# A change to a kernel

A Trainium2 kernel in raw Bass. Each change is traced through the code before it is run; then its result is given, and at the end why.

## The inputs

From the reference program:

~~~python
D_MODEL = 1024
BATCH = 1
SEQ = 512
DEPTH = 2
CHUNK = 64
N_EVEN = (DEPTH + 1) // 2
N_ODD = DEPTH // 2
LRU_WIDTH = 512
LRU_BLOCKS = 8
LRU_BLOCK = LRU_WIDTH // LRU_BLOCKS
LRU_CONV = 4
LRU_C = 8.0
SB_HEADS = 8
SB_HEAD_DIM = 64
SB_WIDTH = SB_HEADS * SB_HEAD_DIM
SB_QBLOCK = 128
EVEN_IN = 2 * LRU_WIDTH + 3 * SB_WIDTH
EVEN_MIX = LRU_WIDTH + SB_WIDTH
SW_HEADS = 16
SW_KV_HEADS = 4
SW_GROUPS = SW_HEADS // SW_KV_HEADS
SW_HEAD_DIM = 64
SW_WINDOW = 128
SW_WINDOW_CHUNKS = SW_WINDOW // CHUNK
ODD_IN = (SW_HEADS + 2 * SW_KV_HEADS) * SW_HEAD_DIM
ROPE_THETA = 10000.0
D_FF = 2816
FFN_CONV = 3
RMS_EPS = 1e-6
kernel_name = "hybrid_rglru_stickbreak_swa_convffn"
~~~

The reference program's inputs, by name, type and shape:

~~~text
x: float32 [1, 512, 1024]
positions: int32 [1, 512]
even_w_in: float32 [1, 1024, 2560]
even_conv_w: float32 [1, 4, 512]
even_conv_b: float32 [1, 512]
lru_w_a: float32 [1, 8, 64, 64]
lru_b_a: float32 [1, 8, 64]
lru_w_x: float32 [1, 8, 64, 64]
lru_b_x: float32 [1, 8, 64]
lru_lambda: float32 [1, 512]
even_w_out: float32 [1, 1024, 1024]
odd_w_qkv: float32 [1, 1024, 1536]
odd_sinks: float32 [1, 16]
odd_w_o: float32 [1, 1024, 1024]
ffn_w_up: float32 [2, 1024, 5632]
ffn_conv_w: float32 [2, 3, 5632]
ffn_conv_b: float32 [2, 5632]
ffn_w_down: float32 [2, 2816, 1024]
norm_mix_pre: float32 [2, 1024]
norm_mix_post: float32 [2, 1024]
norm_ffn_pre: float32 [2, 1024]
norm_ffn_post: float32 [2, 1024]
~~~

## The kernel

This version passes the check below. Parts that the changes do not touch are left out, as marked.

~~~python
from contextlib import ExitStack
import numpy as np
import concourse.bass as bass
from concourse import mybir
F32 = mybir.dt.float32
F32R = mybir.dt.float32r
BF16 = mybir.dt.bfloat16
I32 = mybir.dt.int32
ALU = mybir.AluOpType
ACT = mybir.ActivationFunctionType
AX = mybir.AxisListType
P = 128
T = 512
D = 1024
DT = D // P
TT = T // P
LRU = 512
LT = LRU // P
HD = 64
SB_HEADS = 8
F = 2816
FT = F // P
CHUNK = 64
NCH = T // CHUNK
KV = 4
EPS = 1e-6
SCALE = HD ** -0.5
MASKED = -1e30
RING = 3
UK = 8
DOWN_K = [(0, 8), (8, 16), (16, FT)]
N_IN, N_OUT, N_UP, N_DOWN, N_QKV = 10, 4, FT, 4 * len(DOWN_K), 6
U_IN = 0
U_OUT = [N_IN, 0]
U_UP = [U_OUT[0] + N_OUT, 0]
U_DOWN = [U_UP[0] + N_UP, 0]
U_QKV = U_DOWN[0] + N_DOWN
U_OUT[1] = U_QKV + N_QKV
U_UP[1] = U_OUT[1] + N_OUT
U_DOWN[1] = U_UP[1] + N_UP
N_UNITS = U_DOWN[1] + N_DOWN
G_SHIFT = N_DOWN - 4
N_SUMS = DT - 3
V_CONV = 64
V_CONVB, V_BA, V_BX, V_LAM = V_CONV + 16, V_CONV + 20, V_CONV + 24, V_CONV + 28
V_ROWS0 = V_LAM + 4
V_ROWSF = 4 * 2 * FT
def group_of(u):
    shift = 0
    for layer in range(2):
        if u >= U_DOWN[layer] + N_DOWN:
            shift += G_SHIFT
        elif u >= U_DOWN[layer]:
            return U_DOWN[layer] - shift + (u - U_DOWN[layer]) // len(DOWN_K)
    return u - shift
G_QKV = group_of(U_QKV)
def evacuated(g):
    return g + 1 if g < G_QKV else g + 1 - N_QKV
def dmas_of(u):
    for layer in range(2):
        if U_UP[layer] <= u < U_DOWN[layer]:
            return 2
    return 1
def loaded_at(u):
    return 16 * sum(dmas_of(v) for v in range(u % RING, u + 1, RING) if v >= 2)
def build(nc, io, out):
    es = ExitStack()
    sem_names = {}
    def sem(name):
        sem_names[name] = es.enter_context(nc.semaphore(name))
        return sem_names[name]
    base = (nc.sbuf_base + 31) // 32 * 32
    where = [base]
    def at(name, shape, dt, offset):
        return nc.alloc_sbuf_tensor_at(name, shape, dt, offset=offset)
    def size(shape, dt):
        n = 2 if dt == BF16 else 4
        for s in shape[1:]:
            n *= s
        return (n + 31) // 32 * 32
    def place(name, shape, dt):
        t = at(name, shape, dt, where[0])
        where[0] += size(shape, dt)
        return t
# ... lines 85 to 105 left out
    rcol = place("rcol", [P, TT], F32)
    sink = place("sink", [P, 8], F32)
    sink_row = place("sink_row", [P, 16], F32)
    rbc = place("rbc", [P, T], F32)
    cos_t = place("cos_t", [P, T], F32)
    sin_t = place("sin_t", [P, T], F32)
# ... lines 112 to 123 left out
    class big:
        at_ = big0
    def inbig(name, shape, dt):
        t = at(name, shape, dt, big.at_)
        big.at_ += size(shape, dt)
        assert big.at_ <= where[0], name
        return t
# ... lines 131 to 138 left out
    big.at_ = big0
# ... lines 140 to 150 left out
    gr = inbig("gr", [P, LT, T], F32)
    lru_r = inbig("lru_r", [P, LT, T], F32)
    lru_i = inbig("lru_i", [P, LT, T], F32)
    big.at_ = att0
    SPAN = sum(T - P * j for j in range(TT))
    OFF = [0, T, 2 * T, T + (T - P)]
    z_s = [inbig(f"z_s{b}", [P, SPAN], F32) for b in range(3)]
    sp_lo = [at(f"sp_lo{b}", [P, SPAN], F32R, big.at_ + b * SPAN * 4) for b in range(2)]
    sp = [inbig(f"sp{b}", [P, SPAN], F32) for b in range(2)]
    sp_hi = [inbig("sp_hi0", [P, SPAN], F32R), at("sp_hi1", [P, SPAN], F32R, tmp0)]
    big.at_ = mix0
    qr = inbig("qr", [P, KV, NCH, 2, CHUNK], F32)
    kr = inbig("kr", [P, KV, T], F32)
    v1 = inbig("v1", [P, TT, KV * HD], F32)
    v1s = inbig("v1s", [P, TT, KV * HD], F32)
    rp = [inbig(f"rp{b}", [P, T], F32) for b in range(2)]
    rsw = [inbig(f"rsw{b}", [P, T], F32) for b in range(2)]
    prob = [inbig(f"prob{b}", [P, 8, P], F32) for b in range(2)]
    probT = [inbig(f"probT{b}", [P, 8, P], F32) for b in range(2)]
    out_s = at("out_s", [P, TT, D], F32, big0)
    ps = es.enter_context(nc.psum_tensor("ps", [P, 8 * T], F32))
    def bank(b, n=1):
        return ps[:, T * b:T * (b + n)]
    def group_banks(g):
        return 6 if g == N_IN - 1 else 2 * (g % 3)
    const_in, vec_in, pos_in, gates_in, sink_in = (sem(n) for n in (
        "const_in", "vec_in", "pos_in", "gates_in", "sink_in"))
    x_loaded = [sem(f"x_loaded{q}") for q in range(4)]
    first_in = [sem(f"first_in{n}") for n in range(8)]
    first_hi, first_lo, pregain_in = sem("first_hi"), sem("first_lo"), sem("pregain_in")
    w_loaded = [sem(f"w_loaded{s}") for s in range(RING)]
    w_hi_done, w_lo_done, unit_done, group_evac = (sem(n) for n in (
        "w_hi_done", "w_lo_done", "unit_done", "group_evac"))
    zeroed, consts_cast, vec_mm, vec_done, xt_mm, xt_copied = (sem(n) for n in (
        "zeroed", "consts_cast", "vec_mm", "vec_done", "xt_mm", "xt_copied"))
    hx_hi_done, hx_ready, post_t, x_new, m_copied = (sem(n) for n in (
        "hx_hi_done", "hx_ready", "post_t", "x_new", "m_copied"))
    sq_done, sum_done, ms_mm, std_done, rcol_done, diag_done, bc_mm, rbc_done = (sem(n) for n in (
        "sq_done", "sum_done", "ms_mm", "std_done", "rcol_done", "diag_done", "bc_mm", "rbc_done"))
    setup_v, setup_a = sem("setup_v"), sem("setup_a")
    xc_center, xc_tap, gate_mm, gate_act, lru_act, lru_dve = (sem(n) for n in (
        "xc_center", "xc_tap", "gate_mm", "gate_act", "lru_act", "lru_dve"))
    y_hi_done, y_ready = sem("y_hi_done"), sem("y_ready")
    z_mm, z_copied, abs_done, exp_done, ln_done, sp_done, sp_hi_done, sp_lo_done = (sem(n) for n in (
        "z_mm", "z_copied", "abs_done", "exp_done", "ln_done", "sp_done", "sp_hi_done", "sp_lo_done"))
    cum_mm, t_done, w_done, av_mm = (sem(n) for n in ("cum_mm", "t_done", "w_done", "av_mm"))
    scaled, center, tapped, gelu_done, prod_done, g_hi_done, g_ready = (sem(n) for n in (
        "scaled", "center", "tapped", "gelu_done", "prod_done", "g_hi_done", "g_ready"))
    rope_sw = [sem(f"rope_swapped{b}") for b in range(2)]
    rope_raw, rope_mul, rope_done, v_shift, v_raw = (sem(n) for n in (
        "rope_raw", "rope_mul", "rope_done", "v_shift", "v_raw"))
    k_copied = sem("k_copied")
    s_mm, smax_done, negm_done, p_done, ex_done, sw_step, pn_done, pt_mm, pt_copied, o_mm = (sem(n) for n in (
        "s_mm", "smax_done", "negm_done", "p_done", "ex_done", "sw_step", "pn_done", "pt_mm", "pt_copied", "o_mm"))
    out_mm, out_copied, stored = sem("out_mm"), sem("out_copied"), sem("stored")
    PHASES = [U_IN, U_OUT[0], U_UP[0], U_DOWN[0], U_QKV, U_OUT[1], U_UP[1], U_DOWN[1]]
    FFN_TAPS = V_ROWS0
    def ffn_vec(layer, what, j):
        return FFN_TAPS + V_ROWSF * layer + 2 * FT * what + j
    def gain(which, layer, i):
        c = 16 * which + 8 * layer + i
        return vec[:, c:c + 1]
    def col(c):
        return vec[:, bass.ds(c, 1)] if not isinstance(c, int) else vec[:, c:c + 1]
    def tile_(t, i):
        return t[:, bass.ds(i, 1), :].rearrange("p a t -> p (a t)") if not isinstance(i, int) else t[:, i, :]
    def sw_banks(c):
        return 2 * (1 - c % 2)
    def split_at(layer, u):
        return {0: u + 3, 1: u + 3, 2: None}.get(u - U_UP[layer], u + 2)
    block = es.enter_context(nc.Block())
    def first_piece(n):
        return n % 2, slice(2 * (n // 2), 2 * (n // 2) + 2)
    def piece_signal(n, early, done):
        return done if n >= 6 else early
    def piece_wait(engine, n, early, done):
        if n >= 6:
            engine.wait_ge(done, n - 5)
        else:
            engine.wait_ge(early, n + 1)
    def swap_halves(queue, i, b):
        queue.wait_ge(rope_raw, 2 * i + b + 1)
        for a in range(4):
            c = a ^ 1
            queue.dma_start(rsw[b][32 * a:32 * a + 32, :], rp[b][32 * c:32 * c + 32, :]).then_inc(rope_sw[b], 16)
    @block.sync
    def _(sp_):
        def slot_free(u, i=None, per=0):
            if i is not None:
                sp_.wait_ge(unit_done, i * per + (u - RING + 1))
            elif u >= RING:
                sp_.wait_ge(unit_done, u - RING + 1)
        def load(u, src, dst=None):
            s = u % RING
            sp_.dma_start(w_raw[s][:] if dst is None else dst, src).then_inc(w_loaded[s], 16)
        def cols(w, c0, n=2 * P):
            c = slice(c0, c0 + n) if isinstance(c0, int) else bass.ds(c0, n)
            return w[:, c].rearrange("(k p) n -> p k n", p=P)
        def whole(s, k=UK):
            return w_raw[s][:, 0:k].rearrange("p k b n -> p k (b n)")
        def load_cols(u, w, c0):
            slot_free(u)
            load(u, cols(w, c0), whole(u % RING))
        w_in, w_qkv = io["even_w_in"][0], io["odd_w_qkv"][0]
# ... lines 255 to 284 left out
        sp_.dma_start(sink_row[:], io["odd_sinks"][0:1, :].broadcast_to([P, 16])).then_inc(sink_in, 16)
        sp_.wait_ge(zeroed, 1)
        for g, name in enumerate(("lru_w_a", "lru_w_x")):
            wv = io[name][0].rearrange("(i a) c d -> a c i d", a=2)
            for a in range(2):
                sp_.dma_start(gate_w[64 * a:64 * a + 64, g, :, 64 * a:64 * a + 64], wv[a]).then_inc(gates_in, 16)
        for u in range(3, N_IN):
            load_cols(u, w_in, order[u])
        for layer in range(2):
            if layer == 1:
                for j, c0 in enumerate((D, 0, 256)):
                    load_cols(U_QKV + j, w_qkv, c0)
                def swap(i):
                    swap_halves(sp_, i, 0)
                load_cols(U_QKV + 3, w_qkv, 512)
                swap(0)
                load_cols(U_QKV + 4, w_qkv, 768)
                swap(1)
                load_cols(U_QKV + 5, w_qkv, D + KV * HD)
                swap(2)
                sp_.wait_ge(rope_done, 4)
                for kv in range(KV):
                    a, b = 64 * (kv % 2), 64 * (1 - kv % 2)
                    sp_.dma_start(kr[b:b + 64, kv, :], kr[a:a + 64, kv, :]).then_inc(k_copied, 16)
                for i in range(3, 5):
                    load_cols(U_OUT[layer] + i - 3, io["odd_w_o"][0], 256 * (i - 3))
                    swap(i)
                sp_.wait_ge(v_raw, 4)
                sp_.dma_start(v1s[0:64, 1:TT, :], v1[64:128, 0:TT - 1, :]).then_inc(v_shift, 16)
                sp_.dma_start(v1s[64:128, 1:TT, :], v1[0:64, 1:TT, :]).then_inc(v_shift, 16)
            w_o = (io["even_w_out"], io["odd_w_o"])[layer][0]
            for j in range(2 * layer, N_OUT):
                load_cols(U_OUT[layer] + j, w_o, 256 * j)
            w_up = io["ffn_w_up"][layer]
            def load_up(u, j, i=None):
                slot_free(u, i, RING)
                for b in range(2):
                    load(u, cols(w_up, j * P + F * b, P), w_raw[u % RING][:, :, b, :])
# ... lines 323 to 342 left out
    def _(pool):
        pool.memset(gate_w[:], 0.0).then_inc(zeroed, 1)
        for n in range(8):
            for i in range(1, N_SUMS + 1):
                pool.wait_ge(sq_done, DT * n + i + 1)
                if i == 1:
                    if n:
                        pool.wait_ge(ms_mm, n)
                    ins = pool.tensor_tensor(sumsq[:], sq[0][:], sq[1][:], ALU.add)
                else:
                    pool.wait_ge(sum_done, N_SUMS * n + i - 1)
                    ins = pool.tensor_tensor(sumsq[:], sumsq[:], sq[i % 2][:], ALU.add)
                ins.then_inc(sum_done, 1)
    @block.scalar
    def _(act):
        def split_hi(u, k=UK, i=None, per=RING, cnt=0):
            s = u % RING
            at_ = loaded_at(u)
            act.wait_ge(w_loaded[s], at_ if i is None else i * cnt + at_)
            act.activation(w_hi[s][:, 0:k], w_raw[s][:, 0:k], ACT.Copy).then_inc(w_hi_done, 1)
        def square(n, i, src):
            if i >= 2:
                act.wait_ge(sum_done, N_SUMS * n + max(1, i - 2))
            elif n:
                act.wait_ge(ms_mm, n)
            act.activation(sq[i % 2][:], src, ACT.Square).then_inc(sq_done, 1)
        def root(n):
            act.wait_ge(ms_mm, n + 1)
            act.activation(std[:], bank(7)[:, 0:TT], ACT.Sqrt, scale=1.0 / D, bias=eps).then_inc(std_done, 1)
        eps = narrow[:, 9, 0:1]
        def first_split_hi(n):
            u, ks = first_piece(n)
            act.wait_ge(first_in[n], 16)
            act.activation(w_hi[u][:, ks], w_raw[u][:, ks], ACT.Copy).then_inc(piece_signal(n, first_hi, w_hi_done), 1)
        for i in range(DT):
            if i == 0:
                act.wait_ge(vec_done, 1)
            act.wait_ge(xt_copied, i + 1)
            act.activation(hx_hi[:, i, :], x[:, i, :], ACT.Identity, scale=gain(0, 0, i)).then_inc(hx_hi_done, 1)
            if i % 2 == 0:
                first_split_hi(i)
# ... lines 384 to 387 left out
        act.wait_ge(setup_v, 1)
        act.activation(narrow[:, 1, 0:LT], narrow[:, 0, 0:LT], ACT.Exp, scale=-1.0).then_inc(setup_a, 1)
        def sines():
            act.wait_ge(setup_v, 2)
            act.activation(sin_t[:], ang[:], ACT.Sin).then_inc(setup_a, 1)
            act.activation(cos_t[:], angc[:], ACT.Sin).then_inc(setup_a, 1)
        def sb_softplus(h):
            b = h % 2
            act.wait_ge(z_copied, h + 1)
            if h >= 2:
                act.wait_ge(cum_mm, h - 1)
            act.activation(sp[b][:], z_s[h % 3][:], ACT.Abs).then_inc(abs_done, 1)
            act.wait_ge(abs_done, h + 1)
            act.activation(sp[b][:], sp[b][:], ACT.Exp, scale=-1.0).then_inc(exp_done, 1)
            act.wait_ge(exp_done, h + 1)
            act.activation(sp[b][:], sp[b][:], ACT.Ln, bias=1.0).then_inc(ln_done, 1)
        def sb_weights(h):
            act.wait_ge(t_done, h + 1)
            act.activation(z_s[h % 3][:], z_s[h % 3][:], ACT.Exp).then_inc(w_done, 1)
        def sb_out(ti):
            act.wait_ge(av_mm, 2 * ti + 2)
            act.activation(y_hi[:, LT + ti, :], bank(6 + ti % 2), ACT.Copy).then_inc(y_hi_done, 1)
        def sb_hi(h):
            act.wait_ge(sp_done, h + 1)
            act.activation(sp_hi[h % 2][:], sp[h % 2][:], ACT.Copy).then_inc(sp_hi_done, 1)
        act.wait_ge(vec_done, 2)
        for u in range(N_IN):
# ... lines 415 to 430 left out
            if u == 5:
                act.wait_ge(setup_v, 3)
                act.wait_ge(gate_act, 2 * LT)
                for t in range(LT):
                    act.activation(lru_a[:, t, :], lru_r[:, t, :], ACT.Exp, scale=nlam[:, t:t + 1]).then_inc(lru_act, 1)
                for t in range(LT):
                    act.activation(lru_th[:, t, :], lru_r[:, t, :], ACT.Tanh, scale=plam[:, t:t + 1]).then_inc(lru_act, 1)
            if u == 6:
                act.wait_ge(lru_dve, 3)
# ... lines 440 to 460 left out
        def boundary(bi, n, which, layer, u):
            root(n)
            for i in range(DT):
                act.wait_ge(x_new, DT * bi + i + 1)
                act.activation(hx_hi[:, i, :], x[:, i, :], ACT.Identity, scale=gain(which, layer, i)).then_inc(hx_hi_done, 1)
                square(n + 1, i, x[:, i, :])
            split_hi(u + 2)
            root(n + 1)
        def out_projection(layer, n):
            for j in range(N_OUT):
                u = U_OUT[layer] + j
                split = j > 0
                for b in range(2):
                    m_squares(n, u, j, b)
                if split:
                    split_hi(u + 2)
        def m_squares(n, u, mp, b):
            if b == 0:
                act.wait_ge(m_copied, 4 * (n // 2) + mp + 1)
            else:
                act.wait_ge(group_evac, evacuated(group_of(u)))
            square(n, 2 * mp + b, m[:, 2 * mp + b, :])
        def ffn_up(layer, j, u, i=None):
# ... lines 484 to 486 left out
            if i is not None or j or layer:
                act.wait_ge(prod_done, f)
            act.activation(cg[:], ug[:], ACT.Identity, scale=col(ffn_vec(layer, 2, j)), bias=col(ffn_vec(layer, 3, j))).then_inc(center, 1)
            act.wait_ge(group_evac, evacuated(g) if i is None else i * RING + evacuated(g))
            if i is not None or j or layer:
                act.wait_ge(g_ready, f)
            act.activation(cv[:], uv[:], ACT.Identity, scale=col(ffn_vec(layer, 2, j + FT)), bias=col(ffn_vec(layer, 3, j + FT))).then_inc(center, 1)
            v = split_at(layer, u)
            if v is not None:
# ... lines 496 to 500 left out
        def ffn(layer):
            for j in range(3):
                ffn_up(layer, j, U_UP[layer] + j)
            with act.Fori(0, 5) as i:
                for j in range(RING):
                    ffn_up(layer, i * RING + (3 + j), U_UP[layer] + 3 + j, i)
            for j in range(18, FT):
                ffn_up(layer, j, U_UP[layer] + j)
            for mp in range(4):
                for c in range(3):
                    u = U_DOWN[layer] + 3 * mp + c
                    if c == 2:
                        for b in range(2):
                            m_squares(4 * layer + 3, u, mp, b)
                    v = u + 2
                    if v < U_DOWN[layer] + N_DOWN:
                        k0, k1 = DOWN_K[(3 * mp + c + 2) % 3]
                        split_hi(v, k1 - k0)
                    elif v < N_UNITS:
                        split_hi(v)
        out_projection(0, 1)
        boundary(0, 1, 2, 0, U_UP[0])
        ffn(0)
        boundary(1, 3, 0, 1, U_QKV)
        for k in range(N_QKV):
            if 1 < k < N_QKV - 1:
                split_hi(U_QKV + k + 3)
            if k < N_QKV - 1:
                swap_halves(act, k, 1)
            else:
                act.wait_ge(unit_done, U_QKV + k + 1)
                for t in range(TT):
                    c = T * group_banks(group_of(U_QKV + k)) + 256 * t
                    act.activation(v1[:, t, :], ps[:, c:c + 256], ACT.Identity, scale=rcol[:, t:t + 1]).then_inc(v_raw, 1)
            if k < 2:
                split_hi(U_QKV + k + 3)
        for c in range(NCH + 1):
            if c < NCH:
                kw = HD if c == 0 else P
                for e in range(8):
                    if e == 0:
                        act.wait_ge(negm_done, c + 1)
                        if c >= 2:
                            act.wait_ge(pt_mm, 2 * (c - 1))
                    bk = bank(sw_banks(c), 2).rearrange("p (e k) -> p e k", k=P)
                    act.activation(prob[c % 2][:, e, 0:kw], bk[:, e, 0:kw], ACT.Exp, bias=narrow[:, 4 * (c % 2), e:e + 1],
                                   accum_out=narrow[:, 4 * (c % 2) + 1, e:e + 1]).then_inc(p_done, 1)
                act.activation(narrow[:, 4 * (c % 2) + 2, 0:8], narrow[:, 4 * (c % 2) + 3, 0:8], ACT.Exp).then_inc(ex_done, 1)
            if c == 1:
                split_hi(U_OUT[1] + 2)
            if c >= 1:
# ... lines 552 to 560 left out
                act.activation(y_hi[:, :, CHUNK * d:CHUNK * d + CHUNK],
                               bank(6).rearrange("p (k t) -> p k t", t=CHUNK), ACT.Copy).then_inc(y_hi_done, 1)
        out_projection(1, 5)
        boundary(2, 5, 2, 1, U_UP[1])
# ... lines 565 to 567 left out
    def _(dve):
        def split_lo(u, k=UK, i=None):
            s = u % RING
            dve.wait_ge(w_hi_done, u + 1 if i is None else i * RING + (u + 1))
            dve.tensor_tensor(w_lo[s][:, 0:k], w_raw[s][:, 0:k], w_hi[s][:, 0:k], ALU.subtract).then_inc(w_lo_done, 1)
        def inverse_rms(n):
            dve.wait_ge(std_done, n + 1)
            if n:
                dve.wait_ge(diag_done, n)
            dve.reciprocal(rcol[:], std[:]).then_inc(rcol_done, 1)
            dve.wait_ge(rcol_done, n + 1)
            for t in range(TT):
                ins = dve.tensor_scalar(diag[:, t, :], ident, rcol[:, t:t + 1], None, ALU.mult)
            ins.then_inc(diag_done, 1)
        def spread(n):
            dve.wait_ge(bc_mm, n + 1)
            dve.tensor_copy(rbc[:], bank(6)).then_inc(rbc_done, 1)
        dve.memset(narrow[:, 9, 0:1], EPS)
        dve.wait_ge(const_in, 16)
# ... lines 587 to 590 left out
        def first_split_lo(n):
            u, ks = first_piece(n)
            piece_wait(dve, n, first_hi, w_hi_done)
            dve.tensor_tensor(w_lo[u][:, ks], w_raw[u][:, ks], w_hi[u][:, ks], ALU.subtract).then_inc(piece_signal(n, first_lo, w_lo_done), 1)
# ... lines 595 to 615 left out
        made = [0]
        def step(ins):
            made[0] += 1
            ins.then_inc(chain, 1)
            dve.wait_ge(chain, made[0])
        def rotary_angles():
# ... lines 622 to 652 left out
        def rotary_signs():
            dve.wait_ge(setup_a, 3)
            step(dve.tensor_scalar(sin_t[:], sin_t[:], rope_sign, None, ALU.mult))
            dve.wait_ge(sink_in, 16)
            v = sink_row[:].rearrange("p (k g h) -> p g k h", g=2, h=2)
            for g in range(2):
                step(dve.tensor_copy(sink[64 * g:64 * g + 64, :].rearrange("p (h k) -> p k h", h=2), v[64 * g:64 * g + 64, g]))
        def lru_inputs():
            dve.wait_ge(gate_act, 2 * LT)
            dve.tensor_tensor(lru_i[:], lru_i[:], xc[:], ALU.mult).then_inc(lru_dve, 1)
            dve.wait_ge(lru_act, 2 * LT)
            dve.tensor_tensor(lru_r[:], lru_a[:], lru_a[:], ALU.mult).then_inc(lru_dve, 1)
            dve.wait_ge(lru_dve, 2)
            dve.scalar_tensor_tensor(out=lru_r[:], in0=lru_r[:], scalar=1.0, in1=lru_th[:], op0=ALU.add, op1=ALU.mult).then_inc(lru_dve, 1)
        def lru_scan():
            dve.wait_ge(lru_act, 2 * LT + 1)
            dve.tensor_tensor(lru_i[:], lru_i[:], lru_r[:], ALU.mult).then_inc(lru_dve, 1)
            dve.wait_ge(lru_dve, 4)
            for t in range(LT):
                dve.tensor_tensor_scan(out=xc[:, t, :], data0=lru_a[:, t, :], data1=lru_i[:, t, :], initial=0.0,
                                       op0=ALU.mult, op1=ALU.add).then_inc(lru_dve, 1)
            dve.wait_ge(lru_act, 2 * LT + 2)
            dve.wait_ge(lru_dve, 4 + LT)
            dve.tensor_tensor(lru_r[:], xc[:], gr[:], ALU.mult).then_inc(lru_dve, 1)
        def sb_z(h):
            dve.wait_ge(z_mm, h + 1)
            if h >= 3:
                dve.wait_ge(av_mm, h - 2)
            dve.tensor_copy(z_s[h % 3][:], bank(0, 3)[:, 0:SPAN]).then_inc(z_copied, 1)
        def sb_t(h):
            dve.wait_ge(cum_mm, h + 1)
            dve.tensor_tensor(z_s[h % 3][:], z_s[h % 3][:], bank(3, 3)[:, 0:SPAN], ALU.subtract).then_inc(t_done, 1)
        def sb_out(ti):
            dve.wait_ge(y_hi_done, 1 + ti + 1)
            dve.tensor_tensor(y_lo[:, LT + ti, :], bank(6 + ti % 2), y_hi[:, LT + ti, :], ALU.subtract).then_inc(y_ready, 1)
        def sb_softplus(h):
            dve.wait_ge(ln_done, h + 1)
            dve.scalar_tensor_tensor(out=sp[h % 2][:], in0=z_s[h % 3][:], scalar=0.0, in1=sp[h % 2][:], op0=ALU.max, op1=ALU.add).then_inc(sp_done, 1)
        def sb_lo(h):
            dve.wait_ge(sp_hi_done, h + 1)
            dve.tensor_tensor(sp_lo[h % 2][:], sp[h % 2][:], sp_hi[h % 2][:], ALU.subtract).then_inc(sp_lo_done, 1)
        for u in range(N_IN):
            g = group_of(u)
            dve.wait_ge(unit_done, u + 1)
            if u == 0:
                dve.wait_ge(rbc_done, 1)
            b0 = group_banks(g)
            if u < 2:
                if u:
                    dve.wait_ge(xc_tap, 6 * u)
                for b in range(2):
                    ins = dve.tensor_tensor((ug, uv)[b][:], bank(b0 + b), rbc[:], ALU.mult)
                ins.then_inc(group_evac, 1)
                for s in range(1, 4):
                    for b in range(2):
# ... lines 708 to 712 left out
                        dve.scalar_tensor_tensor(out=xc[:, t, s:], in0=(ug, uv)[b][:, 0:T - s], scalar=col(V_CONV + 4 * (3 - s) + t),
                                                 in1=xc[:, t, s:], op0=ALU.mult, op1=ALU.add).then_inc(xc_tap, 1)
            elif u < 8:
                dst = {1: gr, 2: qT, 3: kT}[u // 2]
                for b in range(2):
# ... lines 718 to 720 left out
                    else:
                        ins = dve.tensor_tensor(dst[:, t, :], bank(b0 + b), rbc[:], ALU.mult)
                ins.then_inc(group_evac, 1)
            else:
                for t in range(TT):
                    c = T * b0 + 256 * t
                    ins = dve.tensor_scalar(v0[:, t, 256 * (u - 8):256 * (u - 8) + 256], ps[:, c:c + 256], rcol[:, t:t + 1], None, ALU.mult)
                ins.then_inc(group_evac, 1)
            if u + 2 >= 3:
                split_lo(u + 2)
# ... lines 731 to 737 left out
            if u == 6:
                lru_scan()
            if u == 7:
                dve.wait_ge(y_hi_done, 1)
                dve.tensor_tensor(y_lo[:, 0:LT, :], lru_r[:], y_hi[:, 0:LT, :], ALU.subtract).then_inc(y_ready, 1)
            if u == 8:
                dve.wait_ge(y_ready, 1)
                sb_z(0)
                sb_softplus(0)
                sb_lo(0)
                sb_z(1)
        for h in range(SB_HEADS):
            if h + 1 < SB_HEADS:
                sb_softplus(h + 1)
            sb_t(h)
            if h + 1 < SB_HEADS:
                sb_lo(h + 1)
            if h + 2 < SB_HEADS:
                sb_z(h + 2)
            if h >= 2 and h % 2 == 0:
                sb_out(h // 2 - 1)
            if h == 1:
                split_lo(U_OUT[0] + 2)
        sb_out(SB_HEADS // 2 - 1)
        def m_copy(n, u, mp, pair):
            dve.wait_ge(unit_done, u + 1)
            for b in range(2):
                dve.tensor_copy(m[:, 2 * mp + b, :], bank(pair + b)).then_inc(group_evac if b else m_copied, 1)
        def out_projection(layer, n):
            for j in range(N_OUT):
                u = U_OUT[layer] + j
                m_copy(n, u, j, group_banks(group_of(u)))
                if j > 0:
                    split_lo(u + 2)
        def residual(bi, n, which, layer, i):
            dve.scalar_tensor_tensor(out=m[:, i, :], in0=m[:, i, :], scalar=gain(which, layer, i), in1=bank(6),
                                     op0=ALU.mult, op1=ALU.mult).then_inc(post_t, 1)
            dve.wait_ge(post_t, DT * bi + i + 1)
            dve.tensor_tensor(x[:, i, :], x[:, i, :], m[:, i, :], ALU.add).then_inc(x_new, 1)
        def boundary(bi, n, post, pre, u):
            inverse_rms(n)
            dve.wait_ge(bc_mm, n + 1)
            def lo(i):
                dve.wait_ge(hx_hi_done, DT * (bi + 1) + i + 1)
                dve.scalar_tensor_tensor(out=hx_lo[:, i, :], in0=x[:, i, :], scalar=gain(*pre, i), in1=hx_hi[:, i, :],
                                         op0=ALU.mult, op1=ALU.subtract).then_inc(hx_ready, 1)
            for i in range(DT):
                residual(bi, n, *post, i)
                if i:
                    lo(i - 1)
            lo(DT - 1)
            split_lo(u + 2)
            inverse_rms(n + 1)
            spread(n + 1)
            dve.wait_ge(rbc_done, (n + 1) // 2 + 1)
        def ffn_up(layer, j, u, i=None):
            f = FT * layer + j
            g = group_of(u)
            b0 = group_banks(g)
            dve.wait_ge(unit_done, u + 1 if i is None else i * RING + (u + 1))
            if i is not None or j or layer:
                dve.wait_ge(tapped, 4 * f)
            dve.tensor_tensor(ug[:], bank(b0), rbc[:], ALU.mult).then_inc(scaled, 1)
            dve.tensor_tensor(uv[:], bank(b0 + 1), rbc[:], ALU.mult).then_inc(group_evac, 1)
            for s in (1, 2):
                for b, (src, dst) in enumerate(((ug, cg), (uv, cv))):
# ... lines 804 to 807 left out
                    dve.scalar_tensor_tensor(out=dst[:, s:], in0=src[:, 0:T - s], scalar=col(ffn_vec(layer, 2 - s, j + FT * b)),
                                             in1=dst[:, s:], op0=ALU.mult, op1=ALU.add).then_inc(tapped, 1)
            v = split_at(layer, u)
            if v is not None:
# ... lines 812 to 817 left out
        def ffn(layer):
            for j in range(3):
                ffn_up(layer, j, U_UP[layer] + j)
            with dve.Fori(0, 5) as i:
                for j in range(RING):
                    ffn_up(layer, i * RING + (3 + j), U_UP[layer] + 3 + j, i)
            for j in range(18, FT):
                ffn_up(layer, j, U_UP[layer] + j)
            for mp in range(4):
                for c in range(3):
                    u = U_DOWN[layer] + 3 * mp + c
                    if c == 2:
                        m_copy(4 * layer + 3, u, mp, group_banks(group_of(u)))
                    v = u + 2
                    if v < U_DOWN[layer] + N_DOWN:
                        k0, k1 = DOWN_K[(3 * mp + c + 2) % 3]
                        split_lo(v, k1 - k0)
                    elif v < N_UNITS:
                        split_lo(v)
        out_projection(0, 1)
        boundary(0, 1, (1, 0), (2, 0), U_UP[0])
        ffn(0)
        boundary(1, 3, (3, 0), (0, 1), U_QKV)
        def rope_finish(i, unit_):
            for b in range(2):
                dve.wait_ge(rope_sw[b], 64 * (i + 1))
                dve.tensor_tensor(rsw[b][:], rsw[b][:], sin_t[:], ALU.mult).then_inc(rope_mul, 1)
                dve.tensor_tensor(rp[b][:], rp[b][:], cos_t[:], ALU.mult).then_inc(rope_mul, 1)
            for b in range(2):
                dve.wait_ge(rope_mul, 4 * i + 2 * b + 2)
                if unit_ == "k":
                    for h in range(2):
                        hh = slice(HD * h, HD * h + HD)
                        dve.tensor_tensor(kr[hh, 2 * b + h, :], rp[b][hh, :], rsw[b][hh, :], ALU.add).then_inc(rope_done, 1)
                else:
                    chunks = [t[b][:].rearrange("p (c t) -> p c t", t=CHUNK) for t in (rp, rsw)]
                    dve.tensor_tensor(qr[:, unit_, :, b, :], chunks[0], chunks[1], ALU.add).then_inc(rope_done, 1)
        for k in range(N_QKV - 1):
            u = U_QKV + k
            b0 = group_banks(group_of(u))
            if k > 2:
                split_lo(u + 2)
            if k:
                rope_finish(k - 1, "k" if k == 1 else k - 2)
                dve.wait_ge(rope_done, 2 * k + 2)
            dve.wait_ge(unit_done, u + 1)
            for b in range(2):
                if k == 0:
                    dve.tensor_tensor(rp[b][:], bank(b0 + b), rbc[:], ALU.mult).then_inc(rope_raw, 1)
                else:
                    dve.scalar_tensor_tensor(out=rp[b][:], in0=bank(b0 + b), scalar=SCALE, in1=rbc[:], op0=ALU.mult, op1=ALU.mult).then_inc(rope_raw, 1)
            if k < 2:
                split_lo(u + 3)
        rope_finish(N_QKV - 2, N_QKV - 3)
        split_lo(U_OUT[1] + 1)
        def sw_max(c):
            kw = HD if c == 0 else P
            o = 4 * (c % 2)
            dve.wait_ge(s_mm, c + 1)
            bk = bank(sw_banks(c), 2).rearrange("p (e k) -> p e k", k=P)
            if c >= 2:
                dve.wait_ge(ex_done, c - 1)
            dve.tensor_reduce(narrow[:, o, 0:8], bk[:, :, 0:kw], AX.X, ALU.max).then_inc(smax_done, 1)
            dve.wait_ge(smax_done, c + 1)
            dve.tensor_tensor(narrow[:, o, 0:8], narrow[:, o, 0:8], sink[:], ALU.max).then_inc(sw_step, 1)
            dve.wait_ge(sw_step, 4 * c + 1)
            dve.tensor_tensor(narrow[:, o + 3, 0:8], sink[:], narrow[:, o, 0:8], ALU.subtract).then_inc(sw_step, 1)
            dve.tensor_scalar(narrow[:, o, 0:8], narrow[:, o, 0:8], -1.0, None, ALU.mult).then_inc(negm_done, 1)
        def sw_norm(c):
            kw = HD if c == 0 else P
            o = 4 * (c % 2)
            dve.wait_ge(ex_done, c + 1)
            dve.tensor_tensor(narrow[:, o + 1, 0:8], narrow[:, o + 1, 0:8], narrow[:, o + 2, 0:8], ALU.add).then_inc(sw_step, 1)
            dve.wait_ge(sw_step, 4 * c + 3)
            dve.reciprocal(narrow[:, o + 1, 0:8], narrow[:, o + 1, 0:8]).then_inc(sw_step, 1)
            dve.wait_ge(sw_step, 4 * c + 4)
            pr = prob[c % 2][:, :, 0:kw]
            dve.tensor_tensor(pr, pr, narrow[:, o + 1, 0:8].unsqueeze(2).broadcast_to([P, 8, kw]), ALU.mult).then_inc(pn_done, 1)
        def sw_lo(c):
            dve.wait_ge(y_hi_done, 1 + LT + c + 1)
            ys = slice(CHUNK * c, CHUNK * c + CHUNK)
            dve.tensor_tensor(y_lo[:, :, ys], bank(6).rearrange("p (k t) -> p k t", t=CHUNK), y_hi[:, :, ys], ALU.subtract).then_inc(y_ready, 1)
        sw_max(0)
        for c in range(NCH):
# ... lines 902 to 924 left out
    def _(pe):
        def three(dst, s_hi, s_lo, r_hi, r_lo, first, last):
            pe.matmul(dst, s_hi, r_hi, start=first, stop=False)
            pe.matmul(dst, s_hi, r_lo, start=False, stop=False)
            return pe.matmul(dst, s_lo, r_hi, start=False, stop=last)
        def unit_ready(u, i=None):
            pe.wait_ge(w_lo_done, u + 1 if i is None else i * RING + (u + 1))
        def banks_free(g, i=None):
            if i is not None:
                pe.wait_ge(group_evac, i * RING + evacuated(g - 3))
            elif g >= 3:
                q = g - 3 - G_QKV
                if 0 <= q < N_QKV - 1:
                    pe.wait_ge(rope_raw, 2 * q + 2)
                elif q == N_QKV - 1:
                    pe.wait_ge(v_raw, TT)
                else:
                    pe.wait_ge(group_evac, evacuated(g - 3))
        def weights(u, k, b):
            s = u % RING
            return w_hi[s][:, k, b, :], w_lo[s][:, k, b, :]
        def columns(u, ks, src, b0, k_first=0, k_last=UK - 1, koff=0):
            for b in range(2):
                for k in ks:
                    last = three(bank(b0 + b), *weights(u, k, b), src[0][:, k + koff, :], src[1][:, k + koff, :],
                                 k + koff == k_first, k + koff == k_last)
            return last
        def tokens(u, b0, fill=None):
            s = u % RING
            for t in range(TT):
                dst = ps[:, T * b0 + 256 * t:T * b0 + 256 * t + 256]
                tt = slice(P * t, P * t + P)
                if fill is not None:
                    fill(t)
                for k in range(UK):
                    r = [w[s][:, k].rearrange("p b n -> p (b n)") for w in (w_hi, w_lo)]
                    last = three(dst, hx_hi[:, k, tt], hx_lo[:, k, tt], r[0], r[1], k == 0, k == UK - 1)
            return last
# ... lines 963 to 965 left out
        def mean_square(n):
            if n:
                pe.wait_ge(std_done, n)
            pe.wait_ge(sum_done, N_SUMS * (n + 1))
            pe.wait_ge(sq_done, DT * (n + 1))
            for t in range(TT):
                for src in (sumsq, *sq):
                    last = pe.matmul(bank(7)[:, t:t + 1], src[:, P * t:P * t + P], ones[:, 0:1], start=src is sumsq, stop=src is sq[1])
            last.then_inc(ms_mm, 1)
        def spread(n):
            pe.wait_ge(diag_done, n + 1)
            pe.matmul(bank(6), ones, diag[:].rearrange("p t c -> p (t c)"), start=True, stop=True).then_inc(bc_mm, 1)
# ... lines 978 to 994 left out
        def unit(u, src, i=None):
            g = group_of(u)
            banks_free(g, i)
            unit_ready(u, i)
            columns(u, range(UK), src, group_banks(g)).then_inc(unit_done, 1)
# ... lines 1000 to 1002 left out
        def turn(i):
            pe.wait_ge(x_loaded[i // 2], 16)
            if i >= 2:
                pe.wait_ge(xt_copied, i - 1)
            for t in range(TT):
                last = pe.transpose(bank(6 + i % 2)[:, P * t:P * t + P], x_in[:, t, P * i:P * i + P], ident)
            last.then_inc(xt_mm, 1)
        def turn_vectors():
            pe.wait_ge(vec_in, 16 * 14)
            pe.wait_ge(vec_done, 1)
            c = 0
            for r, n in enumerate([V_ROWS0] + [4 * FT] * 4):
                last = pe.transpose(bank(5)[:, c:c + n], vrow[0:n, r, :], ident[0:n, 0:n])
                c += n
            last.then_inc(vec_mm, 1)
        turn(0)
        turn(1)
        def fill_start(k):
            if k + 2 < DT:
                turn(k + 2)
            if k == DT - 2:
                turn_vectors()
            if k == DT - 1:
                pe.wait_ge(xt_copied, DT)
                mean_square(0)
        def start_ready(k):
            pe.wait_ge(hx_ready, k + 1)
            if k % 2 == 0:
                piece_wait(pe, k, first_lo, w_lo_done)
                piece_wait(pe, k + 1, first_lo, w_lo_done)
# ... lines 1033 to 1053 left out
        def sb_z(h):
            hh = slice(HD * (h % 2), HD * (h % 2) + HD)
            if h:
                pe.wait_ge(z_copied, h)
            for j in range(TT):
                dst = ps[:, OFF[j]:OFF[j] + T - P * j]
                pe.matmul(dst, kT[hh, h // 2, P * j:P * j + P], qT[hh, h // 2, P * j:T], start=True, stop=False)
                last = pe.matmul(dst[:, 0:P], ident_b[:], mask_b[:], start=False, stop=True)
            last.then_inc(z_mm, 1)
        def sb_cum(h):
            pe.wait_ge(sp_lo_done, h + 1)
            if h:
                pe.wait_ge(t_done, h)
            for j in range(TT):
                for jj in range(j, TT):
                    n = T - P * jj
                    dst = ps[:, 3 * T + OFF[j] + P * (jj - j):3 * T + OFF[j] + P * (jj - j) + n]
                    for part in (sp_hi[h % 2], sp_lo[h % 2]):
                        last = pe.matmul(dst, (tri_r if jj == j else ones_r)[:], part[:, OFF[jj]:OFF[jj] + n],
                                         start=(jj == j and part is sp_hi[h % 2]), stop=(jj == TT - 1 and part is not sp_hi[h % 2]))
            last.then_inc(cum_mm, 1)
        def sb_av(h):
            ti, hh = h // 2, h % 2
            pe.wait_ge(w_done, h + 1)
            if ti >= 2 and hh == 0:
                pe.wait_ge(y_ready, 1 + ti - 1)
            for j in range(TT):
                n = T - P * j
                last = pe.matmul(bank(6 + ti % 2)[HD * hh:HD * hh + HD, P * j:T], v0[:, j, HD * h:HD * h + HD],
                                 z_s[h % 3][:, OFF[j]:OFF[j] + n], start=(j == 0), stop=(j == TT - 1))
            last.then_inc(av_mm, 1)
# ... lines 1085 to 1090 left out
        tokens(u, group_banks(group_of(u)), fill=lambda t: sb_z(1) if t == 2 else None).then_inc(unit_done, 1)
# ... lines 1092 to 1097 left out
        def boundary(n, bi, u):
            mean_square(n)
            spread(n)
            first_two(u, lambda k: pe.wait_ge(hx_ready, DT * (bi + 1) + k + 1),
                      fill=lambda k: mean_square(n + 1) if k == DT - 1 else None)
            spread(n + 1)
        def out_projection(layer):
            first_two(U_OUT[layer], (lambda k: pe.wait_ge(y_ready, 1 if k < LT else k - LT + 2)) if layer == 0 else
                      (lambda k: pe.wait_ge(y_ready, 1 + LT + NCH)))
            for j in range(2, N_OUT):
                unit(U_OUT[layer] + j, y)
        def ffn(layer, bi):
            u0 = U_UP[layer]
            n = 4 * layer + 1
            boundary(n, bi, u0)
            for j in range(2, 5):
                unit(u0 + j, hx)
            with pe.Fori(1, 6) as i:
                for j in range(RING):
                    unit(u0 + 2 + j, hx, i=i)
            for j in range(20, FT):
                unit(u0 + j, hx)
            g_up = group_of(U_DOWN[layer])
            for mp in range(4):
                b0 = group_banks(g_up + mp)
                banks_free(g_up + mp)
                for c, (k0, k1) in enumerate(DOWN_K):
                    u = U_DOWN[layer] + 3 * mp + c
                    unit_ready(u)
                    pe.wait_ge(g_ready, FT * layer + k1)
                    columns(u, range(k1 - k0), gg, b0, k_last=FT - 1, koff=k0).then_inc(unit_done, 1)
# ... lines 1129 to 1139 left out
        def sw_scores(c):
            if c >= 2:
                pe.wait_ge(ex_done, c - 1)
            kw = HD if c == 0 else P
            k0 = 0 if c == 0 else CHUNK * (c - 1)
            for e in range(8):
                kv, hh = e % KV, slice(HD * (e // KV), HD * (e // KV) + HD)
                dst = ps[:, T * sw_banks(c) + P * e:T * sw_banks(c) + P * e + kw]
                last = pe.matmul(dst, qr[hh, kv, c].rearrange("p g t -> p (g t)"), kr[hh, kv, k0:k0 + kw], start=True, stop=True)
            last.then_inc(s_mm, 1)
        def sw_turn(c):
            kw = HD if c == 0 else P
            pe.wait_ge(pn_done, c + 1)
            if c:
                pe.wait_ge(pt_copied, 2 * c)
            for e in range(8):
                last = pe.transpose(ps[0:kw, T * 4 + P * e:T * 4 + P * e + P], prob[c % 2][:, e, 0:kw], ident)
                if e % 4 == 3:
                    last.then_inc(pt_mm, 1)
        def sw_values(c):
            pe.wait_ge(pt_copied, 2 * (c + 1))
            if c:
                pe.wait_ge(y_ready, 1 + LT + c)
            kw = HD if c == 0 else P
            v = v1[0:HD, 0] if c == 0 else (v1[:, (c - 1) // 2] if c % 2 else v1s[:, c // 2])
            for e in range(8):
                kv, h = e % KV, e // KV
                dst = bank(6)[HD * h:HD * h + HD, P * kv:P * kv + P]
                last = pe.matmul(dst, v[:, HD * kv:HD * kv + HD], probT[c % 2][0:kw, e, :], start=True, stop=True)
            last.then_inc(o_mm, 1)
# ... lines 1170 to 1192 left out
_INS = ["x", "positions", "even_w_in", "even_conv_w", "even_conv_b", "lru_w_a", "lru_b_a", "lru_w_x", "lru_b_x",
        "lru_lambda", "even_w_out", "odd_w_qkv", "odd_sinks", "odd_w_o", "ffn_w_up", "ffn_conv_w", "ffn_conv_b",
        "ffn_w_down", "norm_mix_pre", "norm_mix_post", "norm_ffn_pre", "norm_ffn_post"]
def _consts():
    c = np.zeros((P, 4 * P + 2), np.float32)
    s, t = np.arange(P)[:, None], np.arange(P)[None, :]
    c[:, 0:P] = s == t
    c[:, P:2 * P] = 1.0
    c[:, 2 * P:3 * P] = s >= t
    c[:, 3 * P:4 * P] = np.where(s >= t, MASKED, 0.0)
    half = HD // 2
    c[:, 4 * P] = (10000.0 ** (-np.arange(half) / half)).astype(np.float32)[np.arange(P) % half]
    c[:, 4 * P + 1] = np.where(np.arange(P) % HD < half, -1.0, 1.0)
    return c
def kernel(**inputs):
# ... lines 1208 to 1211 left out
    for name in _INS + ["consts"]:
        a = _consts() if name == "consts" else np.ascontiguousarray(inputs[name])
        arrays[f"in_{name}"] = a
        io[name] = nc.dram_tensor(f"in_{name}", a.shape, mybir.dt.from_np(a.dtype), kind="ExternalInput").ap()
    out = nc.dram_tensor("out", (1, T, D), F32, kind="ExternalOutput").ap()
# ... lines 1217 to 1220 left out
~~~

## The check

Each version is built for the chip and then run in the instruction-level simulator with its race detector on. The run must end, and the outputs must be finite and agree with the reference within bounds. A version can fail by a data race, a semaphore race, a deadlock, NaN or inf, wrong values, a read of memory that it has not written, or a refusal by the build. The simulator fills memory that was never written with NaN and refuses most reads of bytes that still belong to an earlier tile. The race detector takes semaphore waits and drains, with what follows from them, as order. Queue order serves between TensorE's matmuls and transposes, except in the row-tile case below; on another engine it does not order a compute instruction's write after an earlier compute instruction's read, whatever the distance. It also counts as data races, when nothing orders them, two engines on one PSUM bank and 32-partition quadrant, reads included; two matmuls from different row tiles of one tiling mode into one bank and quadrant; and two Pool instructions in which different Q7 cores both read or both write the same 16 partitions, the cores being counted from each operand's start partition. A wait on an engine's compute instruction covers its earlier compute instructions. Most reads of SBUF or PSUM bytes last written under another tensor's name are refused, padding included.

## Change 1, to the kernel above

~~~diff
--- before.py
+++ after.py
@@ -163,8 +163,10 @@
     kr = inbig("kr", [P, KV, T], F32)
     v1 = inbig("v1", [P, TT, KV * HD], F32)
     v1s = inbig("v1s", [P, TT, KV * HD], F32)
-    rp = [inbig(f"rp{b}", [P, T], F32) for b in range(2)]
-    rsw = [inbig(f"rsw{b}", [P, T], F32) for b in range(2)]
+    rp = [[inbig(f"rp0{b}", [P, T], F32) for b in range(2)]]
+    rsw = [[inbig(f"rsw0{b}", [P, T], F32) for b in range(2)]]
+    rp.append([at(f"rp1{b}", [P, T], F32, big.at_ + b * T * 4) for b in range(2)])
+    rsw.append([at(f"rsw1{b}", [P, T], F32, big.at_ + (2 + b) * T * 4) for b in range(2)])
     prob = [inbig(f"prob{b}", [P, 8, P], F32) for b in range(2)]
     probT = [inbig(f"probT{b}", [P, 8, P], F32) for b in range(2)]
     out_s = at("out_s", [P, TT, D], F32, big0)
@@ -196,7 +198,7 @@
     cum_mm, t_done, w_done, av_mm = (sem(n) for n in ("cum_mm", "t_done", "w_done", "av_mm"))
     scaled, center, tapped, gelu_done, prod_done, g_hi_done, g_ready = (sem(n) for n in (
         "scaled", "center", "tapped", "gelu_done", "prod_done", "g_hi_done", "g_ready"))
-    rope_sw = [sem(f"rope_swapped{b}") for b in range(2)]
+    rope_sw = [[sem(f"rope_swapped{i}{b}") for b in range(2)] for i in range(2)]
     rope_raw, rope_mul, rope_done, v_shift, v_raw = (sem(n) for n in (
         "rope_raw", "rope_mul", "rope_done", "v_shift", "v_raw"))
     k_copied = sem("k_copied")
@@ -232,7 +234,7 @@
         queue.wait_ge(rope_raw, 2 * i + b + 1)
         for a in range(4):
             c = a ^ 1
-            queue.dma_start(rsw[b][32 * a:32 * a + 32, :], rp[b][32 * c:32 * c + 32, :]).then_inc(rope_sw[b], 16)
+            queue.dma_start(rsw[i % 2][b][32 * a:32 * a + 32, :], rp[i % 2][b][32 * c:32 * c + 32, :]).then_inc(rope_sw[i % 2][b], 16)
     @block.sync
     def _(sp_):
         def slot_free(u, i=None, per=0):
@@ -297,8 +299,8 @@
                 def swap(i):
                     swap_halves(sp_, i, 0)
                 load_cols(U_QKV + 3, w_qkv, 512)
+                load_cols(U_QKV + 4, w_qkv, 768)
                 swap(0)
-                load_cols(U_QKV + 4, w_qkv, 768)
                 swap(1)
                 load_cols(U_QKV + 5, w_qkv, D + KV * HD)
                 swap(2)
@@ -522,18 +524,17 @@
         boundary(0, 1, 2, 0, U_UP[0])
         ffn(0)
         boundary(1, 3, 0, 1, U_QKV)
-        for k in range(N_QKV):
-            if 1 < k < N_QKV - 1:
-                split_hi(U_QKV + k + 3)
-            if k < N_QKV - 1:
-                swap_halves(act, k, 1)
-            else:
-                act.wait_ge(unit_done, U_QKV + k + 1)
-                for t in range(TT):
-                    c = T * group_banks(group_of(U_QKV + k)) + 256 * t
-                    act.activation(v1[:, t, :], ps[:, c:c + 256], ACT.Identity, scale=rcol[:, t:t + 1]).then_inc(v_raw, 1)
-            if k < 2:
-                split_hi(U_QKV + k + 3)
+        swap_halves(act, 0, 1)
+        swap_halves(act, 1, 1)
+        for k in range(2, N_QKV - 1):
+            split_hi(U_QKV + k + 1)
+            swap_halves(act, k, 1)
+        split_hi(U_QKV + N_QKV)
+        act.wait_ge(unit_done, U_QKV + N_QKV)
+        for t in range(TT):
+            c = T * group_banks(group_of(U_QKV + N_QKV - 1)) + 256 * t
+            act.activation(v1[:, t, :], ps[:, c:c + 256], ACT.Identity, scale=rcol[:, t:t + 1]).then_inc(v_raw, 1)
+        split_hi(U_QKV + N_QKV + 1)
         for c in range(NCH + 1):
             if c < NCH:
                 kw = HD if c == 0 else P
@@ -750,10 +751,10 @@
             if h + 1 < SB_HEADS:
                 sb_softplus(h + 1)
             sb_t(h)
+            if h + 2 < SB_HEADS:
+                sb_z(h + 2)
             if h + 1 < SB_HEADS:
                 sb_lo(h + 1)
-            if h + 2 < SB_HEADS:
-                sb_z(h + 2)
             if h >= 2 and h % 2 == 0:
                 sb_out(h // 2 - 1)
             if h == 1:
@@ -838,37 +839,48 @@
         boundary(0, 1, (1, 0), (2, 0), U_UP[0])
         ffn(0)
         boundary(1, 3, (3, 0), (0, 1), U_QKV)
-        def rope_finish(i, unit_):
+        def raw(i):
+            u = U_QKV + i
+            b0 = group_banks(group_of(u))
+            dve.wait_ge(unit_done, u + 1)
+            if i >= 2:
+                dve.wait_ge(rope_done, 2 * i)
             for b in range(2):
-                dve.wait_ge(rope_sw[b], 64 * (i + 1))
-                dve.tensor_tensor(rsw[b][:], rsw[b][:], sin_t[:], ALU.mult).then_inc(rope_mul, 1)
-                dve.tensor_tensor(rp[b][:], rp[b][:], cos_t[:], ALU.mult).then_inc(rope_mul, 1)
+                if i == 0:
+                    ins = dve.tensor_tensor(rp[0][b][:], bank(b0 + b), rbc[:], ALU.mult)
+                else:
+                    ins = dve.scalar_tensor_tensor(out=rp[i % 2][b][:], in0=bank(b0 + b), scalar=SCALE, in1=rbc[:], op0=ALU.mult, op1=ALU.mult)
+                ins.then_inc(rope_raw, 1)
+        def rope_finish(i):
+            r, sw = rp[i % 2], rsw[i % 2]
+            for b in range(2):
+                dve.wait_ge(rope_raw, 2 * i + b + 1)
+                dve.tensor_tensor(r[b][:], r[b][:], cos_t[:], ALU.mult).then_inc(rope_mul, 1)
+                dve.wait_ge(rope_sw[i % 2][b], 64 * (i // 2 + 1))
+                dve.tensor_tensor(sw[b][:], sw[b][:], sin_t[:], ALU.mult).then_inc(rope_mul, 1)
             for b in range(2):
                 dve.wait_ge(rope_mul, 4 * i + 2 * b + 2)
-                if unit_ == "k":
+                if i == 0:
                     for h in range(2):
                         hh = slice(HD * h, HD * h + HD)
-                        dve.tensor_tensor(kr[hh, 2 * b + h, :], rp[b][hh, :], rsw[b][hh, :], ALU.add).then_inc(rope_done, 1)
+                        dve.tensor_tensor(kr[hh, 2 * b + h, :], r[b][hh, :], sw[b][hh, :], ALU.add).then_inc(rope_done, 1)
                 else:
-                    chunks = [t[b][:].rearrange("p (c t) -> p c t", t=CHUNK) for t in (rp, rsw)]
-                    dve.tensor_tensor(qr[:, unit_, :, b, :], chunks[0], chunks[1], ALU.add).then_inc(rope_done, 1)
-        for k in range(N_QKV - 1):
-            u = U_QKV + k
-            b0 = group_banks(group_of(u))
-            if k > 2:
-                split_lo(u + 2)
-            if k:
-                rope_finish(k - 1, "k" if k == 1 else k - 2)
-                dve.wait_ge(rope_done, 2 * k + 2)
-            dve.wait_ge(unit_done, u + 1)
-            for b in range(2):
-                if k == 0:
-                    dve.tensor_tensor(rp[b][:], bank(b0 + b), rbc[:], ALU.mult).then_inc(rope_raw, 1)
-                else:
-                    dve.scalar_tensor_tensor(out=rp[b][:], in0=bank(b0 + b), scalar=SCALE, in1=rbc[:], op0=ALU.mult, op1=ALU.mult).then_inc(rope_raw, 1)
-            if k < 2:
-                split_lo(u + 3)
-        rope_finish(N_QKV - 2, N_QKV - 3)
+                    chunks = [t[b][:].rearrange("p (c t) -> p c t", t=CHUNK) for t in (r, sw)]
+                    dve.tensor_tensor(qr[:, i - 1, :, b, :], chunks[0], chunks[1], ALU.add).then_inc(rope_done, 1)
+        raw(0)
+        raw(1)
+        split_lo(U_QKV + 3)
+        rope_finish(0)
+        raw(2)
+        split_lo(U_QKV + 4)
+        rope_finish(1)
+        split_lo(U_QKV + 5)
+        raw(3)
+        rope_finish(2)
+        raw(4)
+        rope_finish(3)
+        split_lo(U_OUT[1])
+        rope_finish(4)
         split_lo(U_OUT[1] + 1)
         def sw_max(c):
             kw = HD if c == 0 else P
~~~

### Trace

1. The hunks, in order.
 - Placement: `rp`, `rsw` become `[parity][b]`. `rp1b` and `rsw1b` sit at `big.at_` without advancing it, so they overlay `prob`.
 - Semaphores: `rope_sw` becomes four semaphores, `[i % 2][b]`.
 - `swap_halves`: uses set `i % 2` for source, destination and semaphore.
 - SP: `load_cols(U_QKV + 4)` moves ahead of `swap(0)`.
 - ACT: swaps 0 and 1 come first, then `split_hi(U_QKV + k + 1)` and swap k for k = 2..4, then splits +6 and +7 around the `v1` evacuation.
 - DVE stickbreak loop: `sb_z(h + 2)` moves ahead of `sb_lo(h + 1)`.
 - DVE rope: new `raw(i)` and `rope_finish(i)`, with a hand-written schedule of `split_lo` calls.

2. Overlay sizes. `[P, T]` F32 is 2048 B per partition. `rp10` and `rp11` take offsets 0..4095, which is `prob0` (8 * 128 * 4 = 4096 B). `rsw10` and `rsw11` take 4096..8191, which is `prob1`. Is a byte read under the wrong name? `prob[0]` at c = 0 is written by ACT in columns `0:kw` with kw = 64. `sw_norm` and `sw_turn` read only `0:kw`. At c = 1 and c = 2 all 128 columns are written first. No stale name is read.

3. Does ACT's write of `prob[0]` follow the last use of `rp[1]`? ACT waits `negm_done` >= 1, which DVE raises in `sw_max(0)`, after `rope_finish(4)` and `rope_finish(3)`. The latter waited `rope_sw[1][b]` >= 64 * 2 = 128, so the odd DMAs have landed too. This closes. What else occupied those bytes before `raw(1)` depends partly on omitted layout lines and is not guessed at.

4. Counts on `rope_sw`. Each swap adds 4 * 16 = 64. Set 0 serves i = 0, 2, 4 with waits 64, 128, 192, and set 1 serves i = 1, 3 with waits 64, 128. Could swap 2 start before wait 64 is met? Swap 2 needs `rope_raw` from `raw(2)`, which waits `rope_done` >= 4. `rope_finish(0)` makes 4 increments (2 b * 2 h) after meeting the 64. Likewise `raw(3)` waits 6 and `raw(4)` waits 8. The semaphore counts are sound, and that same wait protects reuse of `rp[i % 2]` by `raw(i)`.

5. Stickbreak reorder. `sb_z(h + 2)` now waits `z_mm` >= h + 3 before `sb_lo(h + 1)` runs, and PE's `sb_cum(h + 1)` waits for that `sb_lo`. It is safe only if PE issues z of head h + 2 before cum of head h + 1. The PE loop is in omitted lines, so nothing is concluded from it.

6. The new `rope_finish`, i = 0, b = 0. The lines are `dve.wait_ge(rope_raw, 2 * i + b + 1)`, then `dve.tensor_tensor(r[b][:], r[b][:], cos_t[:], ALU.mult)`, and only then `dve.wait_ge(rope_sw[i % 2][b], ...)`. The multiply writes `rp[0][0]` in place. The same tensor is the source of the swap: `queue.dma_start(rsw[i % 2][b][...], rp[i % 2][b][...])`, which SP issues once `rope_raw` >= 1. Both sides start from the same increment of `rope_raw`. In the old code the `rope_sw` wait stood before both multiplies.

7. Does another wait order the DMA's read before that write? Between `raw(0)` and `rope_finish(0)` DVE runs `raw(1)`, waiting `unit_done` >= U_QKV + 2, and `split_lo(U_QKV + 3)`, waiting `w_hi_done` >= U_QKV + 4.
 - ACT raises that count after issuing swaps 0 and 1 for b = 1, but it never waits for their completion.
 - On SP, swap(0) comes after loads +3 and +4, so the `w_loaded` increment behind the split says nothing about swap(0).
 - The Trainium skill's page "DMA: Bandwidth & Descriptors" states that the full completion semaphore is the ordering an author has, since a DMA's data moves on up to 16 engines after issue.

 No path covers the reads. For b = 0 and for b = 1 the DMA read of `rp` and the DVE write of `rp` are unordered. If the write lands first, already cosine-scaled values go into `rsw`, so the values can be wrong as well. The same holds for i = 1..4.

8. The rest of the rope schedule. ACT's order is swap 0, swap 1, split +3, swap 2, split +4, swap 3, split +5, swap 4, split +6. DVE's order is raw 0, raw 1, split +3, finish 0, raw 2, split +4, finish 1, split +5, raw 3.
 - Split +3: ACT needs `rope_raw` >= 4 first, which `raw(1)` gives.
 - Split +4: ACT needs `rope_raw` >= 6, which `raw(2)` gives.
 - Split +5: `split_lo(U_QKV + 5)` waits `w_hi_done` >= U_QKV + 6. ACT must first pass `queue.wait_ge(rope_raw, 2 * 3 + 1 + 1)` = 8. Increments 7 and 8 come from `raw(3)`, which DVE has placed after this `split_lo`.

 ACT holds at 8 with `rope_raw` at 6, and DVE holds at U_QKV + 6 with the count at U_QKV + 5. This is a cycle. The old ACT order ran split +5 before swap 2, so it had no such cycle.

9. SP loads. Load +4 needs `unit_done` >= U_QKV + 2, and unit +1 depends on no swap, so moving it early is harmless. Load +5 needs unit +2, whose banks belong to groups before QKV. It adds no stop before step 8's.

10. Weighing. Two faults stand. The unordered access of step 6 occurs at `rope_finish(0)`, well before the standstill of step 8, which is reached only after `rope_finish(1)`. Both are certain from the printed lines. The race detector goes by ordering rather than timing, so the pair in `rope_finish(0)` should be met first: swap DMAs reading `rp[0][b]` against the DVE in-place cosine multiply. A deadlock report is the main alternative, if races are reported only for a run that ends. The forecast is a data race.

Verdict before the run: it fails with a data race (chance of passing: 2 in 100).

### Result

The version failed with a data race.

~~~text
RaceCondition: Single-core race (core 0)
WRITE(rp00_119) without proper synchronization with prior op READ(rp00_119) that updates rope_swapped00 to 16, but this WRITE only waited on rope_swapped00 >= 0. The prior op is SDMA packets on HWDGE queue of SP (qSPDynamicHW) engines 0,1,2,3,4,5,6,7,8,9,10,11,12,13,14,15 (#107 on engine 0).
Prior Instruction I-303 :  SP DMACopy wait:S[rope_raw]>=1 out=[dt.float32@rsw00_121_set:[[512, 32], [1, 512]]] in=[dt.float32@rp00_119_set+16384:[[512, 32], [1, 512]]] queue=qSPDynamicHW mode=Copy oob_is_err=True cce_op=AluOpType.bypass single_packet=False ant_dge_precooked=False  update:S[rope_swapped00]+=16
Current Instruction I-2615 : DVE TensorTensor wait:S[rope_raw]>=1 out=[dt.float32@rp00_119_set:[[512, 128], [1, 512]]] in=[dt.float32@rp00_119_set:[[512, 128], [1, 512]], dt.float32@cos_t_76_set:[[512, 128], [1, 512]]] op=AluOpType.mult  update:S[rope_mul]++1
~~~

## Trying a fix

Steps 6 and 7 found the reported race: `I-303` is swap 0's SP read of `rp00`, `I-2615` the in-place cosine multiply, gated by `rope_raw` but by no count of `rope_swapped00`. The full-swap wait must precede it. Step 8's cycle also needs `raw(3)` ahead of split +5.

~~~diff
--- before.py
+++ after.py
@@ -856,6 +856,6 @@
             for b in range(2):
                 dve.wait_ge(rope_raw, 2 * i + b + 1)
+                dve.wait_ge(rope_sw[i % 2][b], 64 * (i // 2 + 1))
                 dve.tensor_tensor(r[b][:], r[b][:], cos_t[:], ALU.mult).then_inc(rope_mul, 1)
-                dve.wait_ge(rope_sw[i % 2][b], 64 * (i // 2 + 1))
                 dve.tensor_tensor(sw[b][:], sw[b][:], sin_t[:], ALU.mult).then_inc(rope_mul, 1)
             for b in range(2):
@@ -875,6 +875,6 @@
         split_lo(U_QKV + 4)
         rope_finish(1)
+        raw(3)
         split_lo(U_QKV + 5)
-        raw(3)
         rope_finish(2)
         raw(4)
~~~

All four DMAs of a swap now land before either multiply, for both `b` and all five `i`. `raw(3)` needs unit +3 and `rope_done` 6, which split +3 and `rope_finish(1)` supply, so `rope_raw` reaches 8 and ACT proceeds to split +5. `raw(4)` already precedes split +6. Counts and order of the splits stay unchanged. The main risk left is the overlay of `rp1b` and `rsw1b` on `prob`, whose earlier occupants are in left-out lines; likely they are dead. Chance of passing: 88 in 100.

The patched version passed the check.

The run confirms that the patched version passes; it was not run on a chip. Moving the swap wait cures the race, and moving `raw(3)` removes the cycle that step 8 derived, though no run tested either hunk alone. What is given up is the overlap of the cosine multiply with the swap that reads the same buffer. The forecast's "likely they are dead" about the bytes under `rp1b` and `rsw1b` guessed at left-out lines.

## Why change 1 failed

The deciding rule, in the Trainium skill's page "DMA: Bandwidth & Descriptors", is that the full completion increment is what shows a DMA's accesses to be over; the wait that lets it start does not. The first kernel was protected by its `rope_sw` wait before both multiplies.

For step 8's cycle the rule is that a wait must not stand ahead of the instruction on whose result its own signal depends.

A chip is exposed to the race too: a late DMA read would carry cosine-scaled values into `rsw`.

The trace in hindsight. The forecast was right. Step 6 decided it by placing the cosine write before the `rope_sw` wait, and step 7 closed the alternative orderings.

Step 8's second fault recounts correctly from the code, but no printed run shows the standstill itself.

Steps 3 and 5 left doubts about omitted layout and PE loop lines. The patched version leaves the overlay and the `sb_z` reorder as they are, so the check accepts both.

To carry over. When a compute instruction that writes a buffer is moved ahead of a DMA's completion wait, check whether that DMA reads or writes the buffer and whether anything else orders the two: the semaphore that let the DMA start does not cover the end of its accesses.
